# A change to a kernel

A Trainium2 kernel in raw Bass. Each change is traced through the code before it is run; then its result is given, and at the end why.

## The inputs

From the reference program:

~~~python
D_MODEL = 1024
BATCH = 1
SEQ = 512
DEPTH = 1
HEAD_DIM = 64
N_FOX_HEADS = 8
N_DIL_HEADS = 8
FOX_WIDTH = N_FOX_HEADS * HEAD_DIM
DIL_WIDTH = N_DIL_HEADS * HEAD_DIM
MIX_WIDTH = FOX_WIDTH + DIL_WIDTH
IN_WIDTH = 3 * FOX_WIDTH + N_FOX_HEADS + 3 * DIL_WIDTH
DILATION_PATTERNS = ((128, 1), (512, 4), (2048, 16))
Q_BLOCK = 128
RMS_EPS = 1e-6
NEG_INF = -1e30
PEER_HEADS = 8
PEER_NKEYS = 128
PEER_EXPERTS = PEER_NKEYS * PEER_NKEYS
PEER_TOPK = 16
PEER_QDIM = 256
PEER_HALF = PEER_QDIM // 2
PEER_CHUNK = 128
N_RET_HEADS = 8
RET_HEAD_DIM = D_MODEL // N_RET_HEADS
RET_WIDTH = N_RET_HEADS * RET_HEAD_DIM
RET_CHUNK = 128
ROPE_BASE = 10000.0
CONV_WIDTH = D_MODEL
CONV_GROUPS = 8
CONV_K = 3
FFN_HIDDEN = -(-8 * D_MODEL // (3 * 256)) * 256
EPS = 1e-6
N_MOD = 6
IN_SPLITS = [RET_WIDTH, RET_WIDTH, RET_WIDTH, RET_WIDTH,
             CONV_WIDTH, CONV_WIDTH, CONV_WIDTH,
             D_MODEL, D_MODEL]
IN_COLS = sum(IN_SPLITS)
_drawn_inputs = setup_inputs
def setup_inputs(seed=0):
    out = dict(first_inputs(seed))
    for name, value in second_inputs(seed + 1).items():
        if name != "x":
            out[name + "_2"] = value
    return out
def setup_inputs(seed=0):
    import zlib
    import numpy as np
    out = dict(_drawn_inputs(seed))
    spreads = {}
    factors = {'b_forget': 23.696,
     'ada_b_2': 3.128,
     'norm_mix_g_2': 8.0,
     'ret_w_out_2': 2.751,
     'norm_ffn_g_2': 64.0,
     'final_norm_g_2': 7.828}
    for name, (base, spread) in spreads.items():
        noise = np.random.default_rng([zlib.crc32(name.encode()), seed]).standard_normal(out[name].shape)
        drawn = base * np.exp(spread * noise) if base else spread * noise
        out[name] = __import__('jax').numpy.asarray(drawn.astype(out[name].dtype))
    for name, factor in factors.items():
        out[name] = (out[name] * factor).astype(out[name].dtype)
    return out
~~~

## The kernel

This version passes the check below. Parts that the changes do not touch are left out, as marked.

~~~python
from contextlib import ExitStack
import numpy as np
import concourse.bass as bass
from concourse import mybir
F32 = mybir.dt.float32
F32R = mybir.dt.float32r
BF16 = mybir.dt.bfloat16
I32 = mybir.dt.int32
U32 = mybir.dt.uint32
ALU = mybir.AluOpType
ACT = mybir.ActivationFunctionType
AX = mybir.AxisListType
T = 512
# ... lines 14 to 16 left out
NW = 4
W_BLOCK1 = 49
W_BLOCK2 = 162
EPS = 1e-6
class Queue:
    def __init__(self, sem):
        self.sem, self.n, self.ops, self.seen = sem, 0, [], {}
    def wait(self, *tokens):
        for t in tokens:
            if t is None:
                continue
            if isinstance(t, list):
                self.wait(*t)
                continue
            sem, value = t
            if self.seen.get(sem.num, 0) < value:
                self.seen[sem.num] = value
                self.ops.append(lambda e, s=sem, v=value: e.wait_ge(s, v))
    def quiet(self, fn, *tokens):
        self.wait(*tokens)
        self.ops.append(fn)
    def do(self, fn, *tokens):
        self.wait(*tokens)
        self.n += 1
        self.ops.append(lambda e: fn(e).then_inc(self.sem, 1))
        return (self.sem, self.n)
# ... lines 43 to 45 left out
class Lane:
    def __init__(self, sem):
        self.sem, self.n = sem, 0
class Slots:
    def __init__(self, bufs):
        self.bufs, self.free, self.i = list(bufs), [[] for _ in bufs], -1
    def take(self):
        assert any(f is not None for f in self.free)
        self.i = (self.i + 1) % len(self.bufs)
        while self.free[self.i] is None:
            self.i = (self.i + 1) % len(self.bufs)
        free, self.free[self.i] = self.free[self.i], None
        return self.i, self.bufs[self.i], free
def build_program(nc, x, wts, ut, vt, skt, small, cst, dmat, augd, pos, adaw, out):
    ctx = ExitStack()
    with ctx:
        def sem(name):
            return ctx.enter_context(nc.semaphore(name))
        base = -(-nc.sbuf_base // 64) * 64
        def at(name, kb, shape, dt):
            return nc.alloc_sbuf_tensor_at(name, shape, dt, offset=base + int(kb * 1024))
        PE, DVE, SC, GP = (Queue(sem(n)) for n in ("s_pe", "s_dve", "s_act", "s_pool"))
        SP = Queue(None)
        lanes = {}
        def dma(name, dst, src, *tokens):
            if name not in lanes:
                lanes[name] = Lane(sem("d_" + name))
            lane = lanes[name]
            if lane.n:
                SP.wait((lane.sem, 16 * lane.n))
            SP.wait(*tokens)
            lane.n += 1
            SP.ops.append(lambda e: e.dma_start(dst, src).then_inc(lane.sem, 16))
            return (lane.sem, 16 * lane.n)
        def copy(dst, src, *tokens, scale=None):
            if scale is None:
                return SC.do(lambda e: e.activation(dst, src, ACT.Copy), *tokens)
            return SC.do(lambda e: e.activation(dst, src, ACT.Copy, scale=scale), *tokens)
        def act(dst, src, func, *tokens, **kw):
            return SC.do(lambda e: e.activation(dst, src, func, **kw), *tokens)
        def tt(dst, a, b, op, *tokens):
            return DVE.do(lambda e: e.tensor_tensor(dst, a, b, op), *tokens)
        def ts(dst, a, s1, s2, op0, op1, *tokens):
            if op1 is None:
                return DVE.do(lambda e: e.tensor_scalar(dst, a, s1, None, op0), *tokens)
            return DVE.do(lambda e: e.tensor_scalar(dst, a, s1, s2, op0, op1), *tokens)
        def stt(dst, a, s, b, op0, op1, *tokens):
            return DVE.do(lambda e: e.scalar_tensor_tensor(out=dst, in0=a, scalar=s, in1=b,
                                                           op0=op0, op1=op1), *tokens)
        def mm(dst, lhs, rhs, start, stop, *tokens, last=False, skip=False):
            def fn(e):
                return e.matmul(dst, lhs, rhs, start=start, stop=stop, skip_group_check=skip)
            return PE.do(fn, *tokens) if last else PE.quiet(fn, *tokens)
        def vcopy(dst, src, *tokens):
            return DVE.do(lambda e: e.tensor_copy(dst, src), *tokens)
        def vset(dst, value, *tokens):
            return DVE.do(lambda e: e.memset(dst, value), *tokens)
        def recip(dst, src, *tokens):
            return DVE.do(lambda e: e.reciprocal(dst, src), *tokens)
        def reduce(dst, src, op, *tokens):
            return DVE.do(lambda e: e.tensor_reduce(dst, src, AX.X, op), *tokens)
        def turned(dst, src, *tokens):
            return PE.do(lambda e: e.transpose(dst, src, ident[:, :]), *tokens)
        def split(H, L, src, *tokens, scale=None):
            a = copy(H, src, *tokens, scale=scale)
            if scale is None:
                return [a, tt(L, src, H.bitcast(F32), ALU.subtract, a, *tokens)]
            return [a, stt(L, src, scale, H.bitcast(F32), ALU.mult, ALU.subtract, a, *tokens)]
# ... lines 114 to 116 left out
        ident = at("ident", 56, [128, 128], F32)
        iota = at("iota", 56.5, [128, 128], F32)
        ones = at("ones", 57, [128, 128], F32)
        identb = at("identb", 57.5, [128, 128], BF16)
        sm = at("sm", 57.75, [128, 144], F32)
        csil = at("csil", 58.3125, [128, 8], F32)
        mod = at("mod", 58.375, [128, 48], F32)
        gmod = at("gmod", 58.5625, [128, 16], F32)
        st = at("st", 58.625, [128, 64], F32)
        invf = at("invf", 58.875, [128, 1], F32)
        XH = at("XH", 60, [128, 8, T], F32R)
        XL = at("XL", 76, [128, 8, T], F32R)
        Tb = Slots([at(f"T{i}", 92 + 2 * i, [128, T], F32) for i in range(7)])
        F = 106
        P = [ctx.enter_context(nc.psum_tensor(f"P{i}", [128, T], F32)) for i in range(8)]
        pfree = [[] for _ in range(8)]
        def take(b):
            free, pfree[b] = pfree[b], None
            assert free is not None, b
            return P[b], free
        class Banks:
            def __init__(self, ids):
                self.ids, self.i = ids, -1
# ... lines 140 to 143 left out
        def everyone():
            now = [(q.sem, q.n) for q in (PE, DVE, SC, GP) if q.n]
            for q in (PE, DVE, SC, GP, SP):
                q.wait(*now)
# ... lines 148 to 151 left out
        state = {"dma": 0, "high": 0, "split": 0, "unit": 0}
# ... lines 153 to 160 left out
        def high_to(n):
            while state["high"] < min(n, len(stream)) and given_back(state["high"]):
                i = state["high"]
                load_to(i + 1)
                high_tok[i] = copy(WH[i % NW][:, :], RAW[i % NRAW][:, :], raw_tok[i], used_tok.get(i - NW))
                state["high"] += 1
        def split_to(n):
            while state["split"] < min(n, len(stream)) and given_back(state["split"]):
                i = state["split"]
                high_to(i + 1)
                s = i % NW
                split_tok[i] = [high_tok[i], tt(WL[s][:, :], RAW[i % NRAW][:, :], WH[s][:, :].bitcast(F32),
# ... lines 173 to 178 stand in the diff
            high_to(i + NW)
            split_to(i + NW - 1)
            assert i in split_tok
            PE.wait(split_tok[i])
            return i, WH[i % NW], WL[i % NW]
# ... lines 184 to 203 left out
        def tile(bank, unit, c, H, L, start, stop, last=False):
# ... lines 205 to 212 left out
        def feature_major(b, H, L, toks):
            bank, free = take(b)
            unit = next_unit()
            PE.wait(free)
            for k in range(8):
                PE.wait(toks[k])
                t = tile(bank, unit, k, H[:, k, :], L[:, k, :], k == 0, k == 7)
                tick()
            return t
        def feature_major_abreast(bs, H, L, toks):
            banks = [take(b) for b in bs]
            units = [next_unit() for _ in bs]
            done = [None] * len(bs)
            for k in range(8):
                PE.wait(toks[k])
                for n, (bank, free) in enumerate(banks):
                    PE.wait(free)
                    done[n] = tile(bank, units[n], k, H[:, k, :], L[:, k, :], k == 0, k == 7)
            return done
        CNT = at("CNT", F + 96, [128, T], F32)
# ... lines 233 to 243 stand in the diff
        d1 = vset(ones[:, :], 1.0)
        vcopy(ident[:, :], CS[:, 0:128], k_c)
        vcopy(identb[:, :], CS[:, 0:128])
        vcopy(iota[:, :], CS[:, 128:256])
        vcopy(CNT[:, :], CS[:, 256:768])
        vcopy(MDB[:, :], CS[:, 768:1280])
        vcopy(MCB[:, :], CS[:, 1280:1792])
        k_k = vcopy(invf[:, :], CS[:, 1792:1793])
        PE.wait(k_k)
        SC.wait(k_k)
        G1, G2, GF, GM, GN, GE = (sm[:, 8 * i:8 * i + 8] for i in range(6))
        ADB = sm[:, 48:96]
# ... lines 256 to 299 stand in the diff
            pend = None
            for k in range(8):
                i, t, f = Tb.take()
                v = last = stt(t[:, :], src[:, k, :], gain[:, k:k + 1], r[:, :], ALU.mult, ALU.mult, s, f, k_s, *more)
                if shift is not None:
                    v = ts(t[:, :], t[:, :], shift[:, k:k + 1], None, ALU.add, None, v)
# ... lines 306 to 308 left out
                def pend(k=k, i=i, t=t, a=a):
                    w = tt(XL[:, k, :], t[:, :], XH[:, k, :].bitcast(F32), ALU.subtract, a)
                    Tb.free[i] = [w]
                    outt.append([a, w])
            pend()
            pfree[b] = [last]
            return outt
        xin_t = [k_x[k // 2] for k in range(8)]
        high_to(NW)
# ... lines 318 to 324 stand in the diff
        cd = nc.dram_tensor("cdram", [2, 4, 8, T], F32, kind="Internal").ap()
        t, *first_qk = feature_major_abreast([1, 2, 3], XH, XL, xtok)
        v = ts(CA[0][:, :], P[1][0:8, :], BF, None, ALU.add, None, t, k_s)
        pfree[1] = [v]
        v2 = stt(CA[1][:, :], CA[0][:, :], -1.0, CA[0][:, :], ALU.mult, ALU.min, v)
        a = act(CA[1][:, :], CA[1][:, :], ACT.Exp, v2)
# ... lines 331 to 343 left out
        for br in range(2):
            for i in range(4):
                cd_tok.append(dma(f"cd{4 * br + i}", cd[br, i], CR[4 * br + i][:, :].bitcast(F32), w3 if br == 0 else w))
# ... lines 347 to 350 left out
        QK = [[at(f"QK{g}{i}", F + 48 + 16 * g + 4 * i, [128, 2, T], F32R) for i in range(4)] for g in range(2)]
        VV = [[at(f"VV{g}{i}", F + 80 + 4 * g + 2 * i, [128, 4, 128], F32R) for i in range(2)] for g in range(2)]
# ... lines 353 to 360 stand in the diff
        def heads_in(g):
            q = QK[g % 2]
# ... lines 363 to 390 left out
        def attend():
            steps = [(g, h, qb) for g in range(8) for h in range(2) for qb in range(4)]
            sb, tr = Banks([2, 3]), Banks([4, 5])
            S, E, N, R, PT = {}, {}, {}, {}, {}
            pt_read = []
            def scores(n):
                g, h, qb = steps[n]
                q = QK[g % 2]
                kw = 128 * (qb + 1)
                b, bank, free = sb.next()
                qs = slice(qb * 128, qb * 128 + 128)
                PE.wait(free, qk_tok[g], fill)
# ... lines 403 to 409 left out
            def soft(n):
                g, h, qb = steps[n]
                kw = 128 * (qb + 1)
# ... lines 413 to 421 left out
            def normal(n):
                g, h, qb = steps[n]
                kw = 128 * (qb + 1)
                i, pbuf, a = E[n]
                c = 4 * (n % 4)
                if g >= 4:
                    a = DVE.do(lambda e: e.tensor_tensor_reduce(
                        out=pbuf[:, 0:kw], in0=pbuf[:, 0:kw], in1=CNT[:, (3 - qb) * 128:T], scale=1.0,
                        scalar=0.0, op0=ALU.mult, op1=ALU.add, accum_out=st[:, c + 2:c + 3]), a)
                v = recip(st[:, c + 3:c + 4], st[:, c + 2:c + 3], a)
                v = ts(pbuf[:, 0:kw], pbuf[:, 0:kw], st[:, c + 3:c + 4], None, ALU.mult, None, v)
                N[n] = (i, pbuf, v)
            def turn(n):
# ... lines 435 to 440 left out
                src = bank[:, 0:128 * (qb + 1)].rearrange("p (k q) -> p k q", q=128)
                R[n] = (b, src, copy(PTH[:, 0:qb + 1, qb * 128:qb * 128 + 128], src, t, pt_read))
            def turn_low(n):
                g, h, qb = steps[n]
                b, src, a = R[n]
# ... lines 446 to 449 left out
            def values(n):
                nonlocal pt_read
                g, h, _ = steps[n]
                bank, free = take(6)
                PE.wait(free, PT[n - 3], PT[n - 2], PT[n - 1], PT[n], v_tok[g])
# ... lines 455 to 463 left out
                rows = slice(64 * h, 64 * h + 64)
                r = split(MH[rows, g, :], ML[rows, g, :], bank[rows, :], t, cd_tok)
                mtok[g] += r
                pfree[6] = r
            ns = len(steps)
            for n in range(ns + 5):
                while n < ns and ready["groups"] <= steps[n][0]:
# ... lines 471 to 487 stand in the diff
            heads_in(g)
        finish_side()
        hT = at("hT", F, [128, 8, T], F32)
        hx = [dma(f"x{j}", hT[:, 2 * j:2 * j + 2, :], xt[:, 2 * j:2 * j + 2, :], mtok) for j in range(4)]
        rms = Rms(4)
        for m in range(8):
# ... lines 494 to 502 stand in the diff
        CSV = at("CSV", F + 56, [128, 4, 8, 16], F32)
        CIX = at("CIX", F + 58, [128, 4, 8, 16], U32)
# ... lines 505 to 516 left out
        def key_scores(hp, qt):
            bank, free = take(6 + hp % 2)
            PE.wait(free, qt, sk)
            ks = slice(hp * 128, hp * 128 + 128)
            for tb in range(4):
                d = bank[:, tb * 128:tb * 128 + 128]
                q = slice(tb * 128, tb * 128 + 128)
                mm(d, QPH[hp % 2][:, q], SKH[:, ks], True, False)
                mm(d, QPH[hp % 2][:, q], SKL[:, ks], False, False)
                t = mm(d, QPL[hp % 2][:, q], SKH[:, ks], False, True, last=tb == 3)
            qfree[hp % 2] = [t]
            a = copy(S[:, hp, :, :], bank[:, :].rearrange("p (b k) -> p b k", b=4), t)
            pfree[6 + hp % 2] = [a]
            stok[hp] = a
# ... lines 531 to 537 left out
        def route():
# ... lines 539 to 544 left out
            for tb in range(4):
                for h in range(8):
                    i, c, f = Tb.take()
                    c = c[:, 0:256]
                    v1 = VAL[:, tb, 2 * h, :].unsqueeze(2).to_broadcast([128, 16, 16])
                    v2 = VAL[:, tb, 2 * h + 1, :].unsqueeze(1).to_broadcast([128, 16, 16])
                    t = tt(c.rearrange("p (a b) -> p a b", a=16), v1, v2, ALU.add,
                           toptok[2 * h, tb], toptok[2 * h + 1, tb], f)
                    t = top16(c, CSV[:, tb, h, :], CIX[:, tb, h, :], t)
                    Tb.free[i] = [t]
                    toptok["c", tb, h] = t
                    yield 6.0
        GR = at("GR", F + 68, [128, 4, 128], F32)
        U1 = at("U1", F + 70, [128, 128], U32)
# ... lines 559 to 570 stand in the diff
        dh = nc.dram_tensor("hdram", [32, 128, 4, T], F32, kind="Internal").ap()
        dg_tok, dh_tok = [], {}
        def gates():
            ittok = []
            for tb in range(4):
                c = CSV[:, tb, :, :]
# ... lines 577 to 585 left out
                for p in range(2):
# ... lines 587 to 591 left out
                    v1 = vcopy(AF[:, :], U1[:, :], v)
                    idv = IDX[:, tb, :, :].rearrange("p (h q) a -> p h q a", q=2)[:, :, p, :]
                    v2 = vcopy(IF[:, :, :], idv)
                    for hh in range(2):
# ... lines 596 to 602 left out
                        v = reduce(IS[:, p, 64 * hh:64 * hh + 64],
                                   D2[:, :].rearrange("p (s a) -> p s a", a=16), ALU.add, v)
                        yield 9.5
                    fin.append(v)
                bank, free = take(6)
                t = None
# ... lines 609 to 650 stand in the diff
                pfree[b] = [a]
                if n % 8 == 7:
# ... lines 653 to 676 stand in the diff
            for q in (PE, DVE, SC, GP):
                q.wait(wq_end)
            yield from gates()
        beside(background())
        hb = Banks([0, 1, 2, 3])
        GI = [at(f"GI{i}", F + 16 + 8 * i, [128, 16, 128], F32) for i in range(2)]
# ... lines 683 to 689 stand in the diff
        a_free = [[], [], []]
        a_ready = {}
        def fetch(g):
            s = g % 2
            gi_tok[g] = [
                dma(f"gi{s}", GI[s][:, :, :], dg[:, :, 4 * g:4 * g + 4, :].rearrange("g p i t -> p g (i t)"),
# ... lines 696 to 710 left out
        for i2 in range(128):
            if i2 == 124:
                finish_side()
                region = [(DVE.sem, DVE.n), (PE.sem, PE.n)]
                SC.wait(region)
                SP.wait(region)
                fetch(0)
            b, bank, free = hb.next()
            unit = next_unit()
            PE.wait(free)
            for k in range(8):
                PE.wait(xtok[k])
# ... lines 723 to 728 left out
            if i2 % 2 == 1:
                tk = dma(f"h{hi}", dh[i2 // 4, :, 2 * (i2 // 2 % 2):2 * (i2 // 2 % 2) + 2, :], hbuf[:, :, :], a)
                HID.free[hi] = [tk]
                dh_tok[i2 // 2] = tk
            if i2 == 126:
                activate(0)
                activate(1)
# ... lines 736 to 741 stand in the diff
                for c in range(6):
                    s = c % 2
                    w = dma(f"aw{s}", AW[s][:, :], adaw[k, :, 1024 * c:1024 * c + 1024], aw_free[s], u_end)
                    dst = ACC[:, 1024 * c:1024 * c + 1024]
                    if k == 0:
                        v = ts(dst, AW[s][:, :], csil[:, 0:1], None, ALU.mult, None, w, k_cs, u_end)
                    else:
                        v = stt(dst, AW[s][:, :], csil[:, k:k + 1], dst, ALU.mult, ALU.add, w, acc_tok[c])
# ... lines 750 to 755 stand in the diff
            unit = next_unit()
            s = i2 % 3
            PE.wait(a_ready[i2])
            ydone = []
            for d in range(8):
                if i2 == 0:
                    banks[d], free = take(d)
                    PE.wait(free)
                ydone.append(tile(banks[d], unit, d, AH[s][:, :], AL[s][:, :], i2 == 0, i2 == 127, last=i2 == 127))
                if i2 > 3:
                    tick()
            a_free[s] = [(PE.sem, PE.n)]
# ... lines 768 to 801 stand in the diff
        QR = [[at(f"QR{i}{j}", F + 64 + 8 * i + 2 * j, [128, T], F32R) for j in range(4)] for i in range(2)]
        offs = [0, 512, 896, 1152, 1280]
        SRH = at("SRH", F + 80, [128, 1280], F32R)
        SRL = at("SRL", F + 85, [128, 1280], F32R)
        COS = at("COS", F + 90, [128, T], F32)
        SIN = at("SIN", F + 92, [128, T], F32)
# ... lines 808 to 814 left out
        for dst, shift in ((SIN, 0.0), (COS, 0.25)):
# ... lines 816 to 829 left out
        Tb.free[ia] = [v]
        Tb.free[ib] = [v]
        qr_free, dm_free, vr_free = [[], []], [[], []], [[], []]
        rtok = [[] for _ in range(8)]
        heads = {}
        def rope(b, H, L, t, free):
            i, u, f = Tb.take()
            j, w, f2 = Tb.take()
            v1 = tt(u[:, :], P[b][:, :], COS[:, :], ALU.mult, t, f, k_cos)
            v2 = tt(w[0:64, :], P[b][64:128, :], SIN[64:128, :], ALU.mult, f2, k_sin)
# ... lines 840 to 846 left out
        def project(h):
            q = QR[h % 2]
            if h == 0:
                tq, tk, tv = feature_major_abreast([0, 1, 7], XH, XL, xtok)
# ... lines 851 to 853 left out
            else:
                tq = feature_major(0, XH, XL, xtok)
                rq = rope(0, q[0], q[1], tq, qr_free[h % 2])
                tk = feature_major(1, XH, XL, xtok)
                rk = rope(1, q[2], q[3], tk, qr_free[h % 2])
                tv = feature_major(0, XH, XL, xtok)
                bv = 0
            i, u, f = Tb.take()
            a = copy(u[:, :], P[bv][:, :], tv, f)
            pfree[bv] = [a]
            t = feature_major(1, XH, XL, xtok)
            bank, free = take(7)
# ... lines 866 to 874 stand in the diff
            kd = dma(f"dm{h % 2}", DM[h % 2][:, :], dmat[:, T * h:T * h + T], dm_free[h % 2])
            heads[h] = (rq + rk, rv, i, sg, a, kd)
        def retain():
# ... lines 878 to 888 stand in the diff
                    rtok[h] = r
                return end
            for h in range(8):
                while h not in heads:
                    yield None
                qk, rv, gi, sg, ga, kd = heads[h]
# ... lines 895 to 922 left out
                PE.wait(free, rv)
                vh, vl = VR[h % 2]
                for kb in range(4):
                    d = bank[:, 128 * kb:T]
                    s = slice(offs[kb], offs[kb + 1])
                    mm(d, vh[:, kb, :], SRH[:, s], kb == 0, False, pts[kb])
                    mm(d, vh[:, kb, :], SRL[:, s], False, False)
# ... lines 930 to 955 stand in the diff
        CH = at("CH", F + 64, [128, 8, T], F32R)
        CL = at("CL", F + 80, [128, 8, T], F32R)
        U = [at(f"UC{i}", F + 96 + 2.0625 * i, [128, 516], F32) for i in range(2)]
        MG = at("MG", F + 16, [128, 8, T], F32)
        mgt = [None] * 8
# ... lines 961 to 972 stand in the diff
                over = [(PE.sem, PE.n), (DVE.sem, DVE.n), (SC.sem, SC.n)]
                DVE.wait(over)
                SC.wait(over)
                uz = [vset(U[i][:, 0:2], 0.0) for i in range(2)]
            u = U[m % 2]
            v = tt(u[:, 2:514], P[bu][:, :], c[:, :], ALU.mult, tu, a, uf[m % 2], uz)
            pfree[bu] = [v]
            v = ts(c[:, :], u[:, 0:512], CW[:, m:m + 1], None, ALU.mult, None, v)
# ... lines 981 to 988 stand in the diff
        def gate(b):
            t = feature_major(b, XH, XL, xtok)
            i, sg, f = Tb.take()
            a = act(sg[:, :], P[b][:, :], ACT.Sigmoid, t, f)
            pfree[b] = [a]
            return i, sg, a
        def merge(m):
            b = 4 * (m % 2)
            ia, sa, aa = gate(b)
            if m == 7:
                ib, sb_, ab = gate(b + 2)
                x_read = [(PE.sem, PE.n)]
# ... lines 1001 to 1003 left out
            v1 = tt(MG[:, m, :], P[b + 1][:, :], sa[:, :], ALU.mult, t, aa)
            pfree[b + 1] = [v1]
            Tb.free[ia] = [v1]
            if m < 7:
                ib, sb_, ab = gate(b + 2)
# ... lines 1009 to 1021 left out
        rms = Rms(4)
        hb = Banks([0, 1, 2, 3])
        for m in range(8):
            b = m % 4
            if m == 0:
                ts3 = feature_major_abreast([0, 1, 2], XH, XL, gtok)
# ... lines 1028 to 1036 stand in the diff
        FHb = at("FHb", F + 60, [128, 11, T], F32R)
        FLb = [at(f"FLb{i}", F + 82 + 2 * i, [128, 1, T], F32R) for i in range(9)]
        ftok = []
# ... lines 1040 to 1046 left out
        for _ in range(2):
# ... lines 1048 to 1054 left out
        sub.free = [Tb.free[i] for i in rest]
        tail = [tl[0][:, :], tl[1][:, :]]
        for m in range(NF):
# ... lines 1058 to 1067 left out
            H, L = fpart(m)
# ... lines 1069 to 1074 left out
        rms = Rms(4)
        for m in range(8):
            bank, free = take(m % 4)
            PE.wait(free)
            for k in range(NF):
                if n % 8 == 0:
                    unit = next_unit()
                H, L = fpart(k)
                PE.wait(ftok[k])
                t = tile(bank, unit, n % 8, H, L, k == 0, k == NF - 1, last=k == NF - 1)
# ... lines 1085 to 1091 stand in the diff
        for k in range(8):
            v = stt(hT[:, k, :], hT[:, k, :], GE[:, k:k + 1], r[:, :], ALU.mult, ALU.mult, s_)
            last.append(dma(f"o{k % 4}", ot[:, k, :], hT[:, k, :], v))
        SP.wait(last)
        block = ctx.enter_context(nc.Block())
        @block.sync
        def _(e):
            SP.play(e)
        @block.tensor
        def _(e):
            PE.play(e)
        @block.vector
        def _(e):
            DVE.play(e)
        @block.scalar
        def _(e):
            SC.play(e)
        @block.gpsimd
        def _(e):
# ... lines 1111 to 1146 left out
    col = lambda m, h: m[:, 128 * h:128 * h + 128]
# ... lines 1148 to 1153 left out
    q, k, v, gr, b, c, u, ga, gb = (w2[:, 1024 * i:1024 * i + 1024] for i in range(9))
# ... lines 1155 to 1172 left out
    small = np.zeros((128, 144), np.float32)
# ... lines 1174 to 1179 left out
    cst, dmat, augd = constants()
# ... lines 1181 to 1192 left out
~~~

## The check

Each version is built for the chip and then run in the instruction-level simulator with its race detector on. The run must end, and the outputs must be finite and agree with the reference within bounds. A version can fail by a data race, a semaphore race, a deadlock, NaN or inf, wrong values, a read of memory that it has not written, or a refusal by the build. The simulator fills memory that was never written with NaN and refuses most reads of bytes that still belong to an earlier tile.

## Change 1, to the kernel above

~~~diff
--- before.py
+++ after.py
@@ -173,6 +173,9 @@
                                                 ALU.subtract, high_tok[i], used_tok.get(i - NW))]
                 load_to(i + NRAW)
                 state["split"] += 1
+        def split_ahead():
+            high_to(state["unit"] + NW)
+            split_to(state["unit"] + NW)
         def next_unit():
             i = state["unit"]
             state["unit"] += 1
@@ -233,11 +236,11 @@
         MDB = at("MDB", F + 98, [128, T], BF16)
         MCB = at("MCB", F + 99, [128, T], BF16)
         CS = at("CS", F + 48, [128, 1793], F32)
-        k_c = dma("c0", CS[:, :], cst)
-        k_s = dma("c1", sm[:, :], small)
         XIN = at("XIN", F, [128, 8, T], F32)
         xt = x.rearrange("(k p) t -> p k t", p=128)
         k_x = [dma(f"x{j}", XIN[:, 2 * j:2 * j + 2, :], xt[:, 2 * j:2 * j + 2, :]) for j in range(4)]
+        k_s = dma("c1", sm[:, :], small)
+        k_c = dma("c0", CS[:, :], cst)
         AD = at("AD", F + 16, [8, 4, T], F32)
         k_ad = dma("c2", AD[:, :, :], augd)
         load_to(NRAW)
@@ -256,44 +259,75 @@
         CW = sm[:, 96:120]
         CV = sm[:, 120:128]
         BF = sm[0:8, 128:129]
-        def root(dst, b, scale, p, *free):
+        def diagonal(b, col, p):
             i, q, f = Tb.take()
             v = []
             for c in range(4):
                 s = slice(128 * c, 128 * c + 128)
                 v.append(DVE.do(lambda e, c=c, s=s: e.tensor_tensor_reduce(
                     out=q[:, s], in0=P[b][:, s], in1=ident[:, :], scale=1.0, scalar=0.0,
-                    op0=ALU.mult, op1=ALU.add, accum_out=st[:, 48 + c:49 + c]), p, f))
+                    op0=ALU.mult, op1=ALU.add, accum_out=st[:, col + c:col + c + 1]), p, f))
             pfree[b] = [v[-1]]
+            return i, q, v
+        def diagonals(q, col, tok):
+            return [ts(q[:, 128 * c:128 * c + 128], ident[:, :], st[:, col + c:col + c + 1], None,
+                       ALU.mult, None, tok) for c in range(4)]
+        def spread(dst, part, *free):
+            i, q, v = part
+            t = mm(P[dst][:, :], ones[:, :], q[:, :], True, True, v, *free, last=True)
+            Tb.free[i] = [t]
+            return t
+        def inverse_root(b, scale, p):
+            i, q, v = diagonal(b, 48, p)
             v = ts(st[:, 52:56], st[:, 48:52], scale, EPS, ALU.mult, ALU.add, v)
             v = recip(st[:, 56:60], st[:, 52:56], v)
             a = act(st[:, 60:64], st[:, 56:60], ACT.Sqrt, v)
-            v = []
-            for c in range(4):
-                v.append(ts(q[:, 128 * c:128 * c + 128], ident[:, :], st[:, 60 + c:61 + c], None, ALU.mult, None, a))
-            t = mm(P[dst][:, :], ones[:, :], q[:, :], True, True, v, *free, last=True)
-            Tb.free[i] = [t]
-            return t
+            return i, q, diagonals(q, 60, a)
         class Rms:
-            def __init__(self, b):
-                self.b, self.k, self.wait = b, 0, None
+            def __init__(self, b, groups=(7, 1), gain=None):
+                self.b, self.groups, self.gain = b, groups, gain
+                self.k, self.n, self.g = 0, 0, 0
+                self.acc, self.new, self.ready = None, None, None
                 self.bank, self.free = take(b)
-            def flush(self):
-                if self.wait:
-                    k, i, sq, a = self.wait
-                    self.p = mm(self.bank[:, :], ones[:, :], sq[:, :], k == 0, k == 7, a, self.free, d1, last=True)
+            def product(self):
+                if self.ready:
+                    i, sq, a = self.ready
+                    self.p = mm(self.bank[:, :], ones[:, :], sq[:, :], self.g == 0,
+                                self.g == len(self.groups) - 1, a, self.free, d1, last=True)
                     Tb.free[i] = [self.p]
-                    self.wait = None
-            def add(self, src, tok):
+                    self.g += 1
+                    self.ready = None
+            def settle(self):
+                if self.new:
+                    i, sq, a = self.new
+                    self.new = None
+                    if self.acc is None:
+                        self.acc = (i, sq, a)
+                    else:
+                        j, acc, b = self.acc
+                        v = tt(acc[:, :], acc[:, :], sq[:, :], ALU.add, a, b)
+                        Tb.free[i] = [v]
+                        self.acc = (j, acc, v)
+                    self.n += 1
+                    if self.n == self.groups[self.k]:
+                        self.ready, self.acc, self.n = self.acc, None, 0
+                        self.k += 1
+            def add(self, k, src, tok):
                 i, sq, sf = Tb.take()
-                a = act(sq[:, :], src, ACT.Square, tok, sf)
-                self.flush()
-                self.wait = (self.k, i, sq, a)
-                self.k += 1
+                kw = {} if self.gain is None else {"scale": self.gain[:, k:k + 1]}
+                a = act(sq[:, :], src, ACT.Square, tok, sf, **kw)
+                self.product()
+                self.settle()
+                self.new = (i, sq, a)
+            def total(self):
+                self.product()
+                self.settle()
+                self.product()
+                return self.p
             def end(self, b):
-                self.flush()
+                part = inverse_root(self.b, 1.0 / 1024, self.total())
                 bank, free = take(b)
-                return bank, root(b, self.b, 1.0 / 1024, self.p, free)
+                return bank, spread(b, part, free)
         def norm_split(src, factor, gain, shift, b, *more):
             r, s = factor
             outt = []
@@ -318,7 +352,7 @@
         split_to(NW - 1)
         rms = Rms(0)
         for k in range(8):
-            rms.add(XIN[:, k, :], xin_t[k])
+            rms.add(k, XIN[:, k, :], xin_t[k])
         xtok = norm_split(XIN, rms.end(1), G1, None, 1)
         CA = [at(f"CA{i}", F + 24 + 2 * i, [8, T], F32) for i in range(4)]
         CR = [at(f"CR{i}", F + 32 + 2 * i, [8, T], F32R) for i in range(8)]
@@ -353,8 +387,9 @@
         fill = []
         for g in range(2):
             for i in range(4):
-                fill.append(vset(QK[g][i][64:128, :, :].bitcast(F32), 0.0, k_k))
-        ones_tok = [vset(QK[g][i][64:68, :, :].bitcast(F32), 1.0, fill) for g in range(2) for i in (0, 2)]
+                fill.append(GP.do(lambda e, q=QK[g][i]: e.memset(q[64:128, :, :].bitcast(F32), 0.0), k_k))
+        ones_tok = [GP.do(lambda e, q=QK[g][i]: e.memset(q[64:68, :, :].bitcast(F32), 1.0), fill)
+                    for g in range(2) for i in (0, 2)]
         mtok = [[] for _ in range(8)]
         qk_tok, v_tok, qk_read, v_read = {}, {}, {}, {}
         ready = {"groups": 0}
@@ -471,17 +506,18 @@
                     yield None
                 if 0 <= n - 4 < ns:
                     turn_low(n - 4)
-                    if steps[n - 4][2] == 3:
-                        values(n - 4)
                 if n < ns:
                     scores(n)
                 if 0 <= n - 1 < ns:
                     soft(n - 1)
                 if 0 <= n - 2 < ns:
                     normal(n - 2)
+                yield 1.5
+                if 0 <= n - 4 < ns and steps[n - 4][2] == 3:
+                    values(n - 4)
                 if 0 <= n - 3 < ns:
                     turn(n - 3)
-                yield 2.9
+                yield 1.4
         heads_in(0)
         beside(attend())
         for g in range(1, 8):
@@ -494,9 +530,11 @@
             t = feature_major(m % 4, MH, ML, mtok)
             v = tt(hT[:, m, :], P[m % 4][:, :], hT[:, m, :], ALU.add, t, hx[m // 2])
             pfree[m % 4] = [v]
-            rms.add(hT[:, m, :], v)
-        xtok = norm_split(hT, rms.end(5), G2, None, 5)
+            rms.add(m, hT[:, m, :], v)
+        split_ahead()
+        factor = rms.end(5)
         everyone()
+        xtok = norm_split(hT, factor, G2, None, 5)
         S = at("S", F + 16, [128, 16, 4, 128], F32)
         VAL = at("VAL", F + 48, [128, 4, 16, 16], F32)
         IDX = at("IDX", F + 52, [128, 4, 16, 16], U32)
@@ -559,12 +597,12 @@
         AF = at("AF", F + 70.5, [128, 128], F32)
         IF = at("IF", F + 71, [128, 8, 16], F32)
         IS = at("IS", F + 71.5, [128, 2, 128], F32)
-        I1T = at("I1T", F + 72.5, [128, T], F32)
-        I2T = at("I2T", F + 74.5, [128, T], F32)
-        GTH = at("GTH", F + 76.5, [128, T], F32R)
-        GTL = at("GTL", F + 78.5, [128, T], F32R)
-        OA = [at(f"OA{i}", F + 80.5 + 4 * i, [128, 2, 4, 128], F32R) for i in range(2)]
-        OB = [at(f"OB{i}", F + 88.5 + 2 * i, [128, 4, 128], F32R) for i in range(2)]
+        IT = at("IT", F + 72.5, [128, 2, T], BF16)
+        GT = at("GT", F + 74.5, [128, 3, T], BF16)
+        IOT = at("IOT", F + 77.5, [128, 128, 4], BF16)
+        GRT = at("GRT", F + 78.5, [128, 2, 128], F32)
+        OE = [at(f"OE{i}", F + 79.5 + 2 * i, [128, 2, 128, 4], BF16) for i in range(3)]
+        OM = [at(f"OM{i}", F + 85.5 + 3 * i, [128, 3, 128, 4], BF16) for i in range(2)]
         HID = Slots([at(f"HID{i}", F + 92.5 + 4 * i, [128, 2, T], F32) for i in range(2)])
         GS = [at(f"GS{i}", F + 16 + 16 * i, [128, 128, 32], F32) for i in range(2)]
         dg = nc.dram_tensor("gdram", [16, 128, 128, 32], F32, kind="Internal").ap()
@@ -609,42 +647,42 @@
                 for n, s in enumerate((IS[:, 0, :], IS[:, 1, :], GR[:, tb, :])):
                     t = turned(bank[:, n * 128:n * 128 + 128], s, fin, vg, free)
                 q = slice(tb * 128, tb * 128 + 128)
-                a1 = copy(I1T[:, q], bank[:, 0:128], t)
-                a2 = copy(I2T[:, q], bank[:, 128:256], t)
-                a3 = copy(GTH[:, q], bank[:, 256:384], t)
-                v = tt(GTL[:, q], bank[:, 256:384], GTH[:, q].bitcast(F32), ALU.subtract, a3)
-                pfree[6] = [a3, v]
+                a2 = copy(IT[:, :, q], bank[:, 0:256].rearrange("p (a b) -> p a b", a=2), t)
+                v = vcopy(GT[:, 0, q], bank[:, 256:384], t)
+                v = tt(GRT[:, 0, :], bank[:, 256:384], GT[:, 0, q], ALU.subtract, v)
+                pfree[6] = [a2, v]
+                v = vcopy(GT[:, 1, q], GRT[:, 0, :], v)
+                v = tt(GRT[:, 1, :], GRT[:, 0, :], GT[:, 1, q], ALU.subtract, v)
+                v = vcopy(GT[:, 2, q], GRT[:, 1, :], v)
                 DVE.wait(t)
-                ittok.append([a1, a2, a3, v])
+                ittok.append([a2, v])
                 yield 1.0
-            oa_free, ob_free = [[], []], [[], []]
+            oe_free, om_free = [[], [], []], [[], []]
             gs_free = [[], []]
             sdone = toptok["c", 3, 7]
-            built = {}
+            for j in range(4):
+                v = vcopy(IOT[:, :, j], iota[:, :])
+            same, scaled = {-1: v}, {}
             def hot(n):
-                s, tb = n % 2, n // 32
-                for j in range(4):
-                    t = 4 * n + j
-                    for half, g in enumerate((GTH, GTL)):
-                        va = ts(OA[s][:, half, j, :], iota[:, :], I1T[:, t:t + 1], g[:, t:t + 1].bitcast(F32),
-                                ALU.is_equal, ALU.mult, ittok[tb], oa_free[s])
-                    if j == 3:
-                        va = ts(OB[s][:, j, :], iota[:, :], I2T[:, t:t + 1], None, ALU.is_equal, None, ob_free[s])
-                    else:
-                        vb = GP.do(lambda e, t=t, j=j, s=s: e.tensor_scalar(
-                            OB[s][:, j, :], iota[:, :], I2T[:, t:t + 1], None, ALU.is_equal),
-                            ittok[tb], ob_free[s])
-                built[n] = [va, vb]
+                q = slice(4 * n, 4 * n + 4)
+                same[n] = tt(OE[n % 3][:, :, :, :], IOT[:, :, :].unsqueeze(1).to_broadcast([128, 2, 128, 4]),
+                             IT[:, :, q].unsqueeze(2).to_broadcast([128, 2, 128, 4]), ALU.is_equal,
+                             same[-1], ittok[n // 32], oe_free[n % 3])
+            def weigh(n):
+                q = slice(4 * n, 4 * n + 4)
+                scaled[n] = tt(OM[n % 2][:, :, :, :],
+                               OE[n % 3][:, 0, :, :].unsqueeze(1).to_broadcast([128, 3, 128, 4]),
+                               GT[:, :, q].unsqueeze(2).to_broadcast([128, 3, 128, 4]), ALU.mult,
+                               same[n], om_free[n % 2])
             def grid(n):
-                s = n % 2
                 b = 6 + n % 2
                 bank, free = take(b)
-                PE.wait(built[n], free)
+                PE.wait(scaled[n], free)
                 for j in range(4):
                     d = bank[:, j * 128:j * 128 + 128]
-                    mm(d, OA[s][:, 0, j, :], OB[s][:, j, :], True, False)
-                    tk = mm(d, OA[s][:, 1, j, :], OB[s][:, j, :], False, True, last=j == 3)
-                oa_free[s], ob_free[s] = [tk], [tk]
+                    for k in range(3):
+                        tk = mm(d, OM[n % 2][:, k, :, j], OE[n % 3][:, 1, :, j], k == 0, k == 2, last=j == 3 and k == 2)
+                oe_free[n % 3], om_free[n % 2] = [tk], [tk]
                 g, o = n // 8, 4 * (n % 8)
                 dst = GS[g % 2][:, :, o:o + 4].rearrange("p i t -> p t i")
                 a = copy(dst, bank[:, :].rearrange("p (t i) -> p t i", t=4), tk, gs_free[g % 2], sdone)
@@ -653,24 +691,33 @@
                     tk = dma(f"g{g % 2}", dg[g], GS[g % 2][:, :, :], a)
                     gs_free[g % 2] = [tk]
                     dg_tok.append(tk)
-            for n in range(129):
+            for n in range(130):
                 if n < 128:
                     hot(n)
-                if n:
-                    grid(n - 1)
+                if 0 <= n - 1 < 128:
+                    weigh(n - 1)
+                if n > 1:
+                    grid(n - 2)
                 yield 4.1
         def queries(hp, b, t):
             qt = split(QPH[hp % 2][:, :], QPL[hp % 2][:, :], P[b][:, :], t, qfree[hp % 2])
             pfree[b] = qt
-            key_scores(hp, qt)
+            return hp, qt
         bg = route()
-        for hp, t in enumerate(feature_major_abreast([0, 1, 2], XH, XL, xtok)):
-            queries(hp, hp, t)
+        ts3 = feature_major_abreast([0, 1, 2], XH, XL, xtok)
+        behind = queries(0, 0, ts3[0])
+        for hp in range(1, 3):
+            now = queries(hp, hp, ts3[hp])
+            key_scores(*behind)
+            behind = now
         beside(bg)
         for hp in range(3, 16):
             b = hp % 4
             t = feature_major(b, XH, XL, xtok)
-            queries(hp, b, t)
+            now = queries(hp, b, t)
+            key_scores(*behind)
+            behind = now
+        key_scores(*behind)
         wq_end = [(PE.sem, PE.n), (DVE.sem, DVE.n), (SC.sem, SC.n)]
         def background():
             yield from bg
@@ -683,7 +730,10 @@
         HI = [at(f"HI{i}", F + 32 + 8 * i, [128, 4, T], F32) for i in range(2)]
         AH = [at(f"AH{i}", F + 48 + 2 * i, [128, T], F32R) for i in range(3)]
         AL = [at(f"AL{i}", F + 54 + 2 * i, [128, T], F32R) for i in range(3)]
-        ACC = at("ACC", 60, [128, 6144], F32)
+        ACC = at("ACC", F + 60, [128, 6144], F32)
+        ACL = at("ACL", F + 60, [128, 6144], F32R)
+        ACH = at("ACH", 60, [128, 6144], F32R)
+        ONE = at("ONE", F + 84, [128, 2], F32R)
         AW = [at(f"AW{i}", 84 + 4 * i, [128, 1024], F32) for i in range(2)]
         gi_free = [[], []]
         gi_tok = {}
@@ -736,6 +786,7 @@
         u_end = (PE.sem, PE.n)
         acc_tok = {}
         k_cs = act(csil[:, :], CV, ACT.Silu, k_s)
+        ach_tok = []
         def modulation():
             aw_free = [[], []]
             for k in range(8):
@@ -750,6 +801,11 @@
                     aw_free[s] = [v]
                     acc_tok[c] = v
                     yield 16
+            for c in range(12):
+                q = slice(512 * c, 512 * c + 512)
+                a = copy(ACH[:, q], ACC[:, q], acc_tok[c // 2], u_end)
+                ach_tok.append([a, tt(ACL[:, q], ACC[:, q], ACH[:, q].bitcast(F32), ALU.subtract, a)])
+                yield 8
         beside(modulation())
         banks = {}
         for i2 in range(128):
@@ -768,34 +824,54 @@
             if i2 + 2 < 128:
                 activate(i2 + 2)
         finish_side()
+        one = vset(ONE[:, :].bitcast(F32), 1.0)
+        split_ahead()
         for d in range(8):
             v = tt(hT[:, d, :], P[d][:, :], hT[:, d, :], ALU.add, ydone[d])
             pfree[d] = [v]
             if d == 0:
-                rms = Rms(0)
-            rms.add(hT[:, d, :], v)
-        r, s_ = rms.end(1)
-        bank, free = take(2)
-        PE.wait(free)
-        for n in range(48):
-            t = mm(bank[:, n:n + 1], ACC[:, n * 128:n * 128 + 128], ones[:, 0:1], True, True,
-                   acc_tok[n // 8], last=n == 47)
-        rms = Rms(3)
-        for k in range(8):
-            v = stt(hT[:, k, :], hT[:, k, :], GF[:, k:k + 1], r[:, :], ALU.mult, ALU.mult, s_)
-            rms.add(hT[:, k, :], v)
-        pfree[1] = [v]
-        v = tt(mod[:, :], bank[:, 0:48], ADB, ALU.add, t)
-        pfree[2] = [v]
+                mbank, free = take(0)
+                PE.wait(free, one, ach_tok)
+                for n in range(48):
+                    w = slice(n * 128, n * 128 + 128)
+                    mm(mbank[:, 2 * n:2 * n + 2], ACH[:, w], ONE[:, :], True, False)
+                    tm = mm(mbank[:, 2 * n:2 * n + 2], ACL[:, w], ONE[:, :], False, True, last=n == 47)
+            if d == 1:
+                rms1 = Rms(1, (2, 2, 2, 1, 1))
+            if d == 2:
+                rms2 = Rms(2, (2, 2, 2, 1, 1), GF)
+                for k in range(2):
+                    rms1.add(k, hT[:, k, :], v)
+                    rms2.add(k, hT[:, k, :], v)
+            if d > 1:
+                rms1.add(d, hT[:, d, :], v)
+                rms2.add(d, hT[:, d, :], v)
+        everyone()
+        v = tt(mod[:, :], mbank[:, 0:96].rearrange("p (n c) -> p n c", c=2)[:, :, 0], ADB, ALU.add, tm)
+        pfree[0] = [v]
+        p1, p2 = rms1.total(), rms2.total()
+        i1_, q1, v1 = diagonal(1, 32, p1)
+        i2_, q2, v2 = diagonal(2, 48, p2)
+        va = ts(st[:, 36:40], st[:, 32:36], 1.0 / 1024, EPS, ALU.mult, ALU.add, v1)
+        va = recip(st[:, 40:44], st[:, 36:40], va)
+        vb = tt(st[:, 52:56], st[:, 48:52], st[:, 40:44], ALU.mult, va, v2)
+        vb = ts(st[:, 52:56], st[:, 52:56], 1.0 / 1024, EPS, ALU.mult, ALU.add, vb)
+        vb = recip(st[:, 56:60], st[:, 52:56], vb)
+        vb = tt(st[:, 56:60], st[:, 56:60], st[:, 40:44], ALU.mult, vb)
+        ab = act(st[:, 60:64], st[:, 56:60], ACT.Sqrt, vb)
+        aa = act(st[:, 44:48], st[:, 40:44], ACT.Sqrt, va)
         v = ts(gmod[:, 0:8], mod[:, 8:16], 1.0, None, ALU.add, None, v)
         v = tt(gmod[:, 0:8], gmod[:, 0:8], GM, ALU.mult, v)
-        v = ts(gmod[:, 8:16], mod[:, 32:40], 1.0, None, ALU.add, None, v)
-        k_mod = tt(gmod[:, 8:16], gmod[:, 8:16], GN, ALU.mult, v)
+        v = tt(gmod[:, 0:8], gmod[:, 0:8], GF, ALU.mult, v)
+        vn = ts(gmod[:, 8:16], mod[:, 32:40], 1.0, None, ALU.add, None, v)
+        k_mod = tt(gmod[:, 8:16], gmod[:, 8:16], GN, ALU.mult, vn)
         SH_M, GT_M, SH_F, GT_F = mod[:, 0:8], mod[:, 16:24], mod[:, 24:32], mod[:, 40:48]
-        DVE.wait(t)
-        SC.wait(t)
-        xtok = norm_split(hT, rms.end(4), gmod[:, 0:8], SH_M, 4, k_mod)
-        everyone()
+        bank, free = take(4)
+        factor = bank, spread(4, (i2_, q2, diagonals(q2, 60, ab)), free)
+        _, free = take(3)
+        t_r1 = spread(3, (i1_, q1, diagonals(q1, 44, aa)), free)
+        xtok = norm_split(hT, factor, gmod[:, 0:8], SH_M, 4, k_mod)
+        h_read = xtok[-1]
         VR = [[at(f"VR{i}{j}", F + 16 + 4 * i + 2 * j, [128, 4, 128], F32R) for j in range(2)] for i in range(2)]
         RH = at("RH", F + 32, [128, 8, T], F32R)
         RL = at("RL", F + 48, [128, 8, T], F32R)
@@ -866,9 +942,16 @@
             for c in range(4):
                 tv = turned(bank[:, 128 * c:128 * c + 128], u[:, 128 * c:128 * c + 128], a, free)
             Tb.free[i] = [tv]
-            rv = split(VR[h % 2][0][:, :, :], VR[h % 2][1][:, :, :],
-                       bank[:, :].rearrange("p (b c) -> p b c", b=4), tv, vr_free[h % 2])
-            pfree[7] = rv
+            b4 = bank[:, :].rearrange("p (b c) -> p b c", b=4)
+            c = 8 * (h % 2)
+            v = reduce(st[:, c:c + 4], b4, ALU.add, tv)
+            v = ts(st[:, c + 4:c + 8], st[:, c:c + 4], -1.0 / 128, None, ALU.mult, None, v)
+            i, u, f = Tb.take()
+            u4 = u[:, :].rearrange("p (b c) -> p b c", b=4)
+            v = tt(u4, b4, st[:, c + 4:c + 8].unsqueeze(2).to_broadcast([128, 4, 128]), ALU.add, v, f)
+            pfree[7] = [v]
+            rv = split(VR[h % 2][0][:, :, :], VR[h % 2][1][:, :, :], u4, v, vr_free[h % 2])
+            Tb.free[i] = rv
             i, sg, f = Tb.take()
             a = act(sg[:, :], P[1][:, :], ACT.Silu, t, f)
             pfree[1] = [a]
@@ -878,11 +961,11 @@
             sr_free = []
             sb = Banks([2, 3])
             ending = None
-            def normal(h, i, y, j, q, gi, sg, ga, t):
+            def normal(h, i, y, part):
                 def end():
-                    v = tt(y[:, :], y[:, :], sg[:, :], ALU.mult, ga)
-                    Tb.free[gi] = [v]
-                    v = tt(y[:, :], y[:, :], P[6][:, :], ALU.mult, v, t)
+                    _, free = take(6)
+                    t = spread(6, part, free)
+                    v = tt(y[:, :], y[:, :], P[6][:, :], ALU.mult, t)
                     pfree[6] = [v]
                     r = split(RH[:, h, :], RL[:, h, :], y[:, :], v)
                     Tb.free[i] = r
@@ -930,26 +1013,22 @@
                     t = mm(d, vl[:, kb, :], SRH[:, s], False, kb == 3, last=kb == 3)
                 sr_free = [t]
                 vr_free[h % 2] = [t]
-                i, y, f = Tb.take()
-                a = copy(y[:, :], bank[:, :], t, f)
-                pfree[4] = [a]
-                yield 3.6
-                bank, free = take(5)
-                t = mm(bank[:, :], ones[:, :], y[:, :], True, True, a, free, last=True)
-                v = stt(y[:, :], bank[:, :], -1.0 / 128, y[:, :], ALU.mult, ALU.add, t)
-                pfree[5] = [v]
                 j, sq, f = Tb.take()
-                a = act(sq[:, :], y[:, :], ACT.Square, v, f)
+                a = act(sq[:, :], bank[:, :], ACT.Square, t, f)
+                v = tt(sg[:, :], bank[:, :], sg[:, :], ALU.mult, ga, t)
+                pfree[4] = [a, v]
                 yield 3.6
                 bank, free = take(5)
                 t = mm(bank[:, :], ones[:, :], sq[:, :], True, True, a, free, last=True)
                 Tb.free[j] = [t]
-                _, free = take(6)
-                t = root(6, 5, 1.0 / 128, t, free)
-                ending = normal(h, i, y, j, sq, gi, sg, ga, t)
+                ending = normal(h, gi, sg, inverse_root(5, 1.0 / 128, t))
                 yield 3.6
             ending()
         project(0)
+        for k in range(8):
+            v = stt(hT[:, k, :], hT[:, k, :], GF[:, k:k + 1], P[3][:, :], ALU.mult, ALU.mult, t_r1, h_read)
+        pfree[3] = [v]
+        h_tok = v
         beside(retain())
         for h in range(1, 8):
             project(h)
@@ -961,12 +1040,12 @@
         ctok = []
         uf = [[], []]
         for m in range(8):
-            tb_ = feature_major(0, XH, XL, xtok)
-            tc = feature_major(1, XH, XL, xtok)
+            bb, bc, bu = ((0, 1, 7), (2, 3, 4), (0, 1, 5))[0 if m == 0 else 2 - m % 2]
+            tb_ = feature_major(bb, XH, XL, xtok)
+            tc = feature_major(bc, XH, XL, xtok)
             i, c, f = Tb.take()
-            a = copy(c[:, :], P[1][:, :], tc, f)
-            pfree[1] = [a]
-            bu = 7 if m == 0 else 2 + m % 2
+            a = copy(c[:, :], P[bc][:, :], tc, f)
+            pfree[bc] = [a]
             tu = feature_major(bu, XH, XL, xtok)
             if m == 0:
                 finish_side()
@@ -981,8 +1060,8 @@
             v = stt(c[:, :], u[:, 1:513], CW[:, 8 + m:9 + m], c[:, :], ALU.mult, ALU.add, v)
             v = stt(c[:, :], u[:, 2:514], CW[:, 16 + m:17 + m], c[:, :], ALU.mult, ALU.add, v)
             uf[m % 2] = [v]
-            v = tt(c[:, :], P[0][:, :], c[:, :], ALU.mult, v, tb_)
-            pfree[0] = [v]
+            v = tt(c[:, :], P[bb][:, :], c[:, :], ALU.mult, v, tb_)
+            pfree[bb] = [v]
             r = split(CH[:, m, :], CL[:, m, :], c[:, :], v)
             Tb.free[i] = r
             ctok.append(r)
@@ -1028,9 +1107,11 @@
             t = ts3[m] if m < 3 else feature_major(b, XH, XL, gtok)
             v = stt(hT[:, m, :], P[b][:, :], GT_M[:, m:m + 1], hT[:, m, :], ALU.mult, ALU.add, t)
             pfree[b] = [v]
-            rms.add(hT[:, m, :], v)
-        xtok = norm_split(hT, rms.end(5), gmod[:, 8:16], SH_F, 5)
+            rms.add(m, hT[:, m, :], v)
+        split_ahead()
+        factor = rms.end(5)
         everyone()
+        xtok = norm_split(hT, factor, gmod[:, 8:16], SH_F, 5)
         FH = at("FH", F + 16, [128, 11, T], F32R)
         FL = at("FL", F + 38, [128, 11, T], F32R)
         NF = 22
@@ -1085,7 +1166,7 @@
                 n += 1
             v = stt(hT[:, m, :], bank[:, :], GT_F[:, m:m + 1], hT[:, m, :], ALU.mult, ALU.add, t)
             pfree[m % 4] = [v]
-            rms.add(hT[:, m, :], v)
+            rms.add(m, hT[:, m, :], v)
         r, s_ = rms.end(5)
         ot = out.rearrange("(k p) t -> p k t", p=128)
         last = []
~~~

### Trace

1. Hunks in order.
- `split_ahead`: weight splits, `WH`/`WL` slots.
- DMA order: `k_x`, `k_s`, `k_c`.
- `root` becomes `diagonal`, `diagonals`, `spread`, `inverse_root`; `Rms` sums squares on DVE in groups; `Tb`, `st` columns.
- `rms.add` takes `k`.
- `QK` memsets move to GpSimd.
- `attend`: `values` moves after a yield.
- `everyone()` moves before `norm_split` (three times).
- New bf16 buffers `IT`, `GT`, `IOT`, `OE`, `OM`, fp32 `GRT`.
- `gates`: bank 6 is copied by ScalarE into `IT` and by VectorE into `GT`; `hot`/`weigh`/`grid` pipeline.
- `key_scores` lags by one.
- `ACC`/`ACL` at F+60, `ACH` at 60, `ONE` at F+84; split loop in `modulation`.
- Second block start: banks 0, 1, 2, 3, 4; `rms1`, `rms2`.
- `project`: mean taken out of V, bank 7, `st[:, 0:16]`.
- `retain`: bank 4 read by `Square` and by `tt`; banks 5, 6.
- Delayed `hT` scaling from bank 3.
- Conv banks rotate.

2. `Rms` with groups (7, 1). `add(0)` parks `new`. `add(1)` settles tile 0 into `acc`, n=1. `add(7)` settles tile 6, n=7, `ready`, k=1. `total`: product g=0 (start), settle tile 7 with `groups[1]`=1, product g=1 (stop). At most three `Tb` slots are held. Each DVE add waits `a, b`; the matmul waits the token of the last add. All eight tiles are summed once. With (2,2,2,1,1) the sum is 8 and g=4 carries stop.

3. `diagonal`/`inverse_root`. The four reductions wait `p, f`; `ts` waits the whole list `v`; `diagonals` waits the Sqrt token, which follows the reductions, so the overwrite of `q` is ordered. `spread` waits the list. `ident` is written by a `vcopy` before `k_k`; whether DVE waits on it before its first read is as before the change. The gain `GF` on ScalarE needs `k_s`: `act(csil..., k_s)` has made SC wait earlier. Closed.

4. GpSimd memsets. The operands are SBUF, legal for that engine. `fill` waits `k_k`, the last read of `CS`, which shares F+48. The Trainium skill, "GPSIMD Engine Reference", warns that consecutive Pool instructions are no barrier; `ones_tok` passes `fill`, and `Queue.wait` emits a wait on `s_pool` ≥ 8. `scores` waits `fill`. `QK` starts at F+48, above `CR` (F+32 to F+48). The consumers of `ones_tok` are in lines left out.

5. First moved `everyone()`. It now precedes `norm_split`, which touches `XH`, `XL`, `Tb`, `hT` and bank 5. The new regions from F+16 are written after the barrier, and `norm_split` touches none of them. `feature_major` waits `xtok[k]`. Bank 5 is handed on through `pfree`.

6. `gates`, bank 6, tb=0. The old chain was `a1, a2, a3` on ScalarE, then `tt(GTL..., bank[:, 256:384], ..., a3)`: the VectorE read came after the last ScalarE read. The new lines:
- `a2 = copy(IT[:, :, q], bank[:, 0:256]..., t)` on ScalarE, waits `t` only.
- `v = vcopy(GT[:, 0, q], bank[:, 256:384], t)` on VectorE, waits `t` only.
- `tt(GRT[:, 0, :], bank[:, 256:384], GT[:, 0, q], ALU.subtract, v)` waits `v` only.

Does any line order `a2` against the two VectorE reads? `t` is the third transpose. Both engines are released by the same `s_pe` value. `a2` appears in `pfree[6]` and `ittok`, both consumed later. No DVE wait on `s_act` at the value of `a2` can come before the `vcopy`, since the two are emitted back to back with no such token. `P[6]` is [128, 512] fp32, exactly one 2 KiB bank, and both reads cover all 128 partitions. The Trainium skill, "PSUM — Partial Sum Buffer", states that a ScalarE read and a VectorE read of one bank and quadrant collide, also at disjoint columns. The pair is unordered on every schedule, for tb=0 to 3: a PSUM bank conflict.

7. Rest of `gates`. `IT` holds indices 0 to 127, exact in bf16. `GT` is a three-part bf16 split, about 24 bits. `GRT` reuse at tb=1 is ordered, since the chain of `v` waits precedes it. Offsets from F: `IT` 72.5–74.5, `GT` 74.5–77.5, `IOT` 77.5–78.5, `GRT` 78.5–79.5, `OE` 79.5–85.5, `OM` 85.5–91.5, `HID` from 92.5: no overlap. `same[-1]` is the last `IOT` copy. Trip n=3: `hot(3)` writes `OE[0]`, freed by `grid(0)` at trip 2; `weigh(2)` writes `OM[0]`, same token. Trip n=2: `weigh(1)` writes `OM[1]`, first use. Trip 129: `grid(127)` only. The broadcast operands have three free dims; the strided matmul operands step 4 elements. Nothing printed refuses them.

8. Lagged `key_scores`. `queries(2)` writes `QPH[0]` and waits `qfree[0]`, set by `key_scores(0)` in the trip hp=1. `key_scores(15)` runs after the loop. When `route` first reads `stok` relative to the lag lies in lines left out.

9. `ACC` at F+60 spans to F+84, over `GR` through `OE`. Its first write waits `u_end`, a PE token after `finish_side()` at i2=124; the last grid matmul follows `weigh(127)` and all `OE`/`OM` reads. `ACL` aliases `ACC`: the subtract reads and writes the same bytes in place after `a`. `ACH` covers 60–84 KiB over `XH`/`XL`, waits `u_end`; `AW` starts at 84. `ONE` at F+84 is set after many DVE waits on later PE tokens. `ONE` is written through an F32 view and used as F32R; the Trainium skill does not say whether that is refused, so a build refusal stays possible but unshown.

10. Second block start. `take(0)` follows `pfree[0] = [v]`. The 48 groups in bank 0 run in sequence, each start followed by its own accumulate, so cleared bits harm no open group. `Tb` use: each `Rms` holds at most three, six of seven. `everyone()` comes before `norm_split` overwrites `ACH`. The factor sqrt(r1²/(mean(g²h²)·r1²+eps)) with `gmod` times `GF` equals the two chained norms. The late scaling waits `t_r1` and `h_read`; `pfree[3]` is set before `retain` takes bank 3.

11. `retain`, bank 4. `act(sq, bank, ACT.Square, t, f)` on ScalarE and `tt(sg, bank, sg, ALU.mult, ga, t)` on VectorE. `ga` is the earlier Silu token, not the Square. Both reads of the whole bank hang on `t` alone: the same conflict again, once for each of the eight heads. Centring V per token over the head dimension is linear and gives the centred output.

12. Conv banks: m=0 (0,1,7), m=1 index 1 (2,3,4), m=2 index 2 (0,1,5). At m=0 `retain` uses banks 2 to 6, disjoint. Each bank is returned through `pfree`.

13. Weighing. Two unordered ScalarE/VectorE read pairs on one PSUM bank are certain from the printed lines: step 6 in `gates` first, step 11 later. A refusal over the F32R operands or broadcast patterns would come earlier but rests on nothing printed. A pass would need the detector to ignore read against read in one bank. The forecast is a data race, reported at bank 6 in `gates` for tb=0.

Verdict before the run: it fails with a data race (chance of passing: 27 in 100).

### Result

The version failed with a data race.

~~~text
PsumBankConflict: PSUM bank conflict (core 0): Activation READ(P6) and the earlier DVE READ(P6) both use PSUM bank 6, partitions 0-31, and nothing orders them: the earlier instruction is DVE instruction #1177 and engine Activation is only synchronized with DVE instructions through #1175.
Prior Instruction I-20170 : DVE TensorCopy wait:S[s_pe]>=377 out=[dt.bfloat16@GT_137_set:[[1536, 128], [1, 128]]] in=[dt.float32@P6_set+256:[[512, 128], [1, 128]]]  update:S[s_dve]++1
Current Instruction I-24232 : ACT Activation wait:S[s_pe]>=377 out=[dt.bfloat16@IT_136_set:[[1024, 128], [512, 2], [1, 128]]] in=[dt.float32@P6_set:[[512, 128], [1, 256]], 0, 1, 0] func=ActivationFunctionType.Copy  update:S[s_act]++1
~~~

## Trying a fix

Step 6 found this: the Activation READ(P6) is `a2`, I-24232; the earlier DVE READ(P6), I-20170 and #1177, is the `vcopy` into `GT`. Both wait `s_pe` >= 377. That `vcopy` must wait for `a2`; step 11's bank 4 pair in `retain` needs the same order.

~~~diff
--- before.py
+++ after.py
@@ -649,5 +649,5 @@
                 q = slice(tb * 128, tb * 128 + 128)
                 a2 = copy(IT[:, :, q], bank[:, 0:256].rearrange("p (a b) -> p a b", a=2), t)
-                v = vcopy(GT[:, 0, q], bank[:, 256:384], t)
+                v = vcopy(GT[:, 0, q], bank[:, 256:384], t, a2)
                 v = tt(GRT[:, 0, :], bank[:, 256:384], GT[:, 0, q], ALU.subtract, v)
                 pfree[6] = [a2, v]
@@ -1016,5 +1016,5 @@
                 j, sq, f = Tb.take()
                 a = act(sq[:, :], bank[:, :], ACT.Square, t, f)
-                v = tt(sg[:, :], bank[:, :], sg[:, :], ALU.mult, ga, t)
+                v = tt(sg[:, :], bank[:, :], sg[:, :], ALU.mult, ga, t, a)
                 pfree[4] = [a, v]
                 yield 3.6
~~~

The `vcopy` now follows `a2`, and the `tt` into `GRT` follows the `vcopy`, so bank 6 has one reader at a time. In `retain` the multiply follows the Square. Neither ScalarE read waits for the VectorE work it now precedes, so no cycle arises, and no space is added. The run had stopped in `gates`, so a later fault in the second block, or wrong values, could still show. Chance of passing: 77 in 100.

The patched version passed the check.

The pass confirms both orders in the simulator; the patched version was not run on a chip. The patch cures the fault and gives up the overlap of the two engines' reads of banks 6 and 4. No run tested the patch without the `retain` hunk, so its need rests on the printed lines and the bank rule. The cause's "must wait for `a2`" is too strong: `a2` could instead wait on the `tt` into `GRT`.

## Why change 1 failed

The rule comes from the Trainium skill, "PSUM — Partial Sum Buffer": two engines on one bank and quadrant collide, reads against reads and disjoint columns included. Before the change, the VectorE read `tt(GTL..., a3)` waited on the last ScalarE copy, and in `retain` only ScalarE's `copy(y[:, :], bank[:, :], t, f)` read bank 4.

A run on the chip is at risk too: that page reports status 1004 and mostly wrong data for colliding readers. Whether these two reads would overlap in time there was not shown.

The trace in hindsight. The trace's forecast of a data race at bank 6 was right. Step 6 decided it, naming both instructions, their shared token `t` and the bank rule. Step 11's pair on bank 4 in `retain` is ordered in the patched version; its failure was not run. The result settles step 13's doubt: the detector flags read against read. The build accepted `ONE` set through an F32 view (step 9) and the broadcast operands (step 7). Steps 4 and 8 rested on left-out lines (`ones_tok` consumers, `stok` in `route`), and step 3 closed the `ident` wait on unchanged behaviour; the patched version keeps those lines and passed in the simulator.

To carry over. When a change lets two engines access one PSUM bank in the same quadrant, reads included, check that one access waits, directly or through a chain of waits, for the other to complete. A shared wait on the producing matmul or transpose does not order them, even at disjoint columns.
